# A change to a kernel

A Trainium2 kernel in raw Bass. Each change is traced through the code before it is run; then its result is given, and at the end why.

## The inputs

From the reference program:

~~~python
D_MODEL = 1024
BATCH = 1
SEQ = 512
DEPTH = 2
N_MIXERS = 2
N_RWKV = (DEPTH + 1) // 2
N_CONV = DEPTH // 2
RWKV_HEAD = 64
RWKV_HEADS = D_MODEL // RWKV_HEAD
D_DECAY_LORA = 64
D_AAA_LORA = 64
D_GATE_LORA = 128
N_LERP = 6
LNX_EPS = RWKV_HEAD * 1e-5
CONV_WIDTH = 31
CONV_LN_EPS = 1e-5
N_GROUPS = 4
EXPERTS_PER_GROUP = 8
N_EXPERTS = N_GROUPS * EXPERTS_PER_GROUP
TOP_K = 2
D_EXPERT = D_MODEL // 4
RMS_EPS = 1e-6
kernel_name = "hybrid_rwkv7_conformer_hmoe"
_drawn_inputs = setup_inputs
def setup_inputs(seed: int = 0) -> dict:
    key = jax.random.key(seed)
    ks = iter(jax.random.split(key, 64))
    D, f = D_MODEL, jnp.float32
    def nrm(shape, scale):
        return jax.random.normal(next(ks), shape, f) * scale
    def unif(shape, lo, hi):
        return jax.random.uniform(next(ks), shape, f, lo, hi)
    n_idx = jnp.arange(D, dtype=f) / (D - 1)
    w0_base = -7.0 + 5.0 * n_idx ** 0.9 + 0.5
    inp = {}
    inp["x"] = nrm((BATCH, SEQ, D), 1.0)
    inp["norm1_g"] = 1.0 + nrm((DEPTH, D), 0.02)
    inp["norm2_g"] = 1.0 + nrm((DEPTH, D), 0.02)
    inp["final_g"] = 1.0 + nrm((D,), 0.02)
    R = N_RWKV
    inp["rwkv_mu"] = unif((R, N_LERP, D), 0.0, 1.0)
    inp["rwkv_w_rkv"] = nrm((R, 3, D, D), D ** -0.5)
    inp["rwkv_w0"] = w0_base[None] + nrm((R, D), 0.1)
    inp["rwkv_w1"] = nrm((R, D, D_DECAY_LORA), D ** -0.5)
    inp["rwkv_w2"] = nrm((R, D_DECAY_LORA, D), 0.1 * D_DECAY_LORA ** -0.5)
    inp["rwkv_a0"] = nrm((R, D), 0.1)
    inp["rwkv_a1"] = nrm((R, D, D_AAA_LORA), D ** -0.5)
    inp["rwkv_a2"] = nrm((R, D_AAA_LORA, D), 0.1 * D_AAA_LORA ** -0.5)
    inp["rwkv_g1"] = nrm((R, D, D_GATE_LORA), D ** -0.5)
    inp["rwkv_g2"] = nrm((R, D_GATE_LORA, D), D_GATE_LORA ** -0.5)
    inp["rwkv_k_k"] = 0.85 + nrm((R, D), 0.02)
    inp["rwkv_k_a"] = 1.0 + nrm((R, D), 0.02)
    inp["rwkv_r_k"] = -0.04 + nrm((R, RWKV_HEADS, RWKV_HEAD), 0.02)
    inp["rwkv_ln_g"] = 1.0 + nrm((R, D), 0.02)
    inp["rwkv_ln_b"] = nrm((R, D), 0.02)
    inp["rwkv_w_o"] = nrm((R, D, D), D ** -0.5)
    Cn = N_CONV
    inp["conv_w_pw1"] = nrm((Cn, D, 2 * D), D ** -0.5)
    inp["conv_b_pw1"] = nrm((Cn, 2 * D), 0.02)
    inp["conv_w_dw"] = nrm((Cn, CONV_WIDTH, D), CONV_WIDTH ** -0.5)
    inp["conv_b_dw"] = nrm((Cn, D), 0.02)
    inp["conv_ln_g"] = 1.0 + nrm((Cn, D), 0.02)
    inp["conv_ln_b"] = nrm((Cn, D), 0.02)
    inp["conv_w_pw2"] = nrm((Cn, D, D), D ** -0.5)
    inp["conv_b_pw2"] = nrm((Cn, D), 0.02)
    inp["moe_w_group"] = nrm((DEPTH, D, N_GROUPS), D ** -0.5)
    inp["moe_b_group"] = nrm((DEPTH, N_GROUPS), 0.01)
    inp["moe_w_expert"] = nrm((DEPTH, D, N_EXPERTS), D ** -0.5)
    inp["moe_b_expert"] = nrm((DEPTH, N_EXPERTS), 0.01)
    inp["moe_w_gate"] = nrm((DEPTH, N_EXPERTS, D, D_EXPERT), D ** -0.5)
    inp["moe_w_up"] = nrm((DEPTH, N_EXPERTS, D, D_EXPERT), D ** -0.5)
    inp["moe_w_down"] = nrm((DEPTH, N_EXPERTS, D_EXPERT, D), D_EXPERT ** -0.5)
    return inp
def setup_inputs(seed=0):
    import zlib
    import numpy as np
    out = dict(_drawn_inputs(seed))
    spreads = {}
    factors = {'final_g': 3.004,
     'rwkv_w1': 3.97,
     'rwkv_w2': 3.971,
     'conv_b_pw1': 2.74,
     'conv_ln_b': 2.846,
     'conv_b_pw2': 3.231,
     'moe_b_expert': 2.922}
    for name, (base, spread) in spreads.items():
        noise = np.random.default_rng([zlib.crc32(name.encode()), seed]).standard_normal(out[name].shape)
        drawn = base * np.exp(spread * noise) if base else spread * noise
        out[name] = __import__('jax').numpy.asarray(drawn.astype(out[name].dtype))
    for name, factor in factors.items():
        out[name] = (out[name] * factor).astype(out[name].dtype)
    return out
~~~

## The kernel

This version passes the check below. Parts that the changes do not touch are left out, as marked.

~~~python
import numpy as np
import concourse.bass as bass
from concourse import mybir
from contextlib import ExitStack
D = 1024
T = 512
DEPTH = 2
P = 128
TT = T // P
C = D // P
N_EXP = 32
N_GRP = 4
# ... lines 13 to 23 left out
        self.tensor, self.at = tensor, start
    def take(self, *shape, parts=P):
        n = 1
        for s in shape:
            n *= s
        v = self.tensor[0:parts, self.at:self.at + n]
        self.at += n
        assert self.at <= self.tensor.shape[1], (self.at, self.tensor.shape)
        if len(shape) == 2:
            v = v.rearrange("p (a b) -> p a b", b=shape[1])
        if len(shape) == 3:
            v = v.rearrange("p (a b c) -> p a b c", b=shape[1], c=shape[2])
        return v
class Steps:
    def __init__(self, sem, n=0):
        self.sem, self.n = sem, n
    def done(self, ins):
# ... lines 41 to 43 left out
class Signal:
    def __init__(self, made, sem, at, per_trip):
        self.made, self.sem, self.at, self.per_trip = made, sem, at, per_trip
    def by(self, trip):
        return self.per_trip * trip + self.at
    def now(self):
        assert self.made[0] % self.per_trip == self.at - 1, self.at
        self.made[0] += 1
        return self.sem
def signals(sem, n):
    made = [0]
    return [Signal(made, sem, i + 1, n) for i in range(n)]
class Turn:
    def __init__(self, sem, before):
        self.sem, self.before = sem, before
    def by(self, n):
        return self.before + n
def bass_hybrid_rwkv7_conformer_hmoe(nc, a, out):
# ... lines 62 to 69 left out
    with ctx:
        def sb(name, shape, dt=fp32):
            return ctx.enter_context(nc.sbuf_tensor(name, shape, dt))
        def sem(name):
            return ctx.enter_context(nc.semaphore(name))
        h = sb("h", [P, TT, D])
        ident = sb("ident", [P, P])
        ones = sb("ones", [P, P])
        earlier = sb("earlier", [P, P])
        slot_of_col = sb("slot_of_col", [P, P])
        expert_iota = sb("expert_iota", [P, N_EXP])
        group_iota = sb("group_iota", [P, N_EXP])
        round_starts = sb("round_starts", [P, T // SLOTS - 1])
# ... lines 83 to 96 stand in the diff
        wg_rows = a["moe_w_gate"].rearrange("l e (p c) f -> (l e) p c f", p=P)
        wu_rows = a["moe_w_up"].rearrange("l e (p c) f -> (l e) p c f", p=P)
        wd_rows = a["moe_w_down"].rearrange("l e (k p) d -> (l e) p k d", p=P)
        top = Arena(big)
        ring = [dict(up=top.take(2, C, F_EXP), down=top.take(2, D)) for _ in range(RING)]
        stage_base = top.at
# ... lines 103 to 106 left out
        norm_squares = sem("norm_squares")
# ... lines 108 to 116 left out
        class Moe:
            def __init__(self, layer):
                m = Arena(big, stage_base)
                self.layer = layer
                self.n_params = 5
                self.g_row = m.take(D)
                self.w_route = m.take(C, N_GRP + N_EXP)
                self.b_route = m.take(N_GRP + N_EXP)
                self.ss, self.rstd = m.take(TT), m.take(TT)
                self.hn = [m.take(D) for _ in range(TT)]
                self.x = [m.take(D) for _ in range(2)]
                hnT_at = m.at
                self.hnT = m.take(C, T)
                self.dead_at_end = m.at
                over = Arena(big, hnT_at)
# ... lines 132 to 171 left out
                self.params_in = sem("moe_params_in" + s)
# ... lines 173 to 186 left out
                self.w_in = [sem(f"w_in{j}_" + s) for j in range(RING)]
# ... lines 188 to 236 left out
        def sp_moe_params(m, sp):
            i = m.layer
            with nc.allow_non_contiguous_dma("small router tables"):
                sp.dma_start(m.g_row, a["norm2_g"][i:i + 1, :].broadcast_to([P, D])).then_inc(m.params_in, 16)
                sp.dma_start(m.w_route[:, :, 0:N_GRP],
                             a["moe_w_group"][i].rearrange("(p c) g -> p c g", p=P)).then_inc(m.params_in, 16)
                sp.dma_start(m.w_route[:, :, N_GRP:],
                             a["moe_w_expert"][i].rearrange("(p c) g -> p c g", p=P)).then_inc(m.params_in, 16)
                sp.dma_start(m.b_route[:, 0:N_GRP],
                             a["moe_b_group"][i:i + 1, :].broadcast_to([P, N_GRP])).then_inc(m.params_in, 16)
                sp.dma_start(m.b_route[:, N_GRP:],
                             a["moe_b_expert"][i:i + 1, :].broadcast_to([P, N_EXP])).then_inc(m.params_in, 16)
        def sp_load_expert(m, sp, j, e):
            n = m.layer * N_EXP + e
            for src, dst in ((wg_rows, ring[j]["up"][:, 0]), (wu_rows, ring[j]["up"][:, 1]), (wd_rows, ring[j]["down"])):
                s = src[n:n + 1] if isinstance(n, int) else src[bass.ds(n, 1)]
                sp.dma_start(dst, s.rearrange("o p k f -> (o p) k f")).then_inc(m.w_in[j], 16)
        def sp_moe_weights(m, sp, first, then=lambda: None):
            for j, free in first:
                free()
                sp_load_expert(m, sp, j, j)
            with sp.Fori(1, NG) as g:
# ... lines 259 to 264 left out
            with sp.If(rounds > 1):
                with sp.Fori(1, rounds) as r:
                    with sp.Fori(0, NG) as g:
                        for j in range(RING):
                            sp.wait_ge(m.down_done, FREE2 + N_EXP * r + 4 * g + (j - 3))
                            sp_load_expert(m, sp, j, g * RING + j)
# ... lines 271 to 276 stand in the diff
                    act.wait_ge(m.squares.sem, m.squares.by(t))
                nc.scalar.activation(dump, h[:, t, :], ACT.Square, accum_out=m.ss[:, t:t + 1]).then_inc(m.squares.sem, 1)
            rstd = m.rstd[:, first:end]
            act.wait_ge(m.rstd_step.sem, m.rstd_step.by(3 * g + 1))
            nc.scalar.activation(rstd, rstd, ACT.Ln).then_inc(m.rstd_step.sem, 1)
            act.wait_ge(m.rstd_step.sem, m.rstd_step.by(3 * g + 2))
            nc.scalar.activation(rstd, rstd, ACT.Exp, scale=-0.5).then_inc(m.rstd_step.sem, 1)
        def act_norm(m, act, tile_ready, groups):
            def columns(g):
                for t in range(*groups[g]):
# ... lines 287 to 293 stand in the diff
                    columns(g - 1)
            columns(len(groups) - 1)
        def dve_norm(m, dve, tile_ready, groups):
            def rows(g):
                dve.wait_ge(m.rstd_step.sem, m.rstd_step.by(3 * g + 3))
                if g == 0:
                    dve.wait_ge(m.params_in, 16 * m.n_params)
                for t in range(*groups[g]):
                    if t >= len(m.hn):
                        dve.wait_ge(m.hnT_in_psum.sem, m.hnT_in_psum.by(t - len(m.hn) + 1))
                    nc.vector.scalar_tensor_tensor(out=m.hn[t % len(m.hn)], in0=h[:, t, :], scalar=m.rstd[:, t:t + 1],
                                                   in1=m.g_row, op0=ALU.mult, op1=ALU.mult).then_inc(m.hn_ready.sem, 1)
                    dve.wait_ge(m.hn_ready.sem, m.hn_ready.by(t + 1))
            for g, (first, end) in enumerate(groups):
                for t in range(first, end):
                    tile_ready(t)
                if g and groups is LAST_ALONE:
                    rows(g - 1)
                dve.wait_ge(m.squares.sem, m.squares.by(end))
                nc.vector.tensor_scalar(m.rstd[:, first:end], m.ss[:, first:end], 1.0 / D, RMS_EPS, ALU.mult,
                                        ALU.add).then_inc(m.rstd_step.sem, 1)
                if groups is not LAST_ALONE or end == TT:
# ... lines 316 to 327 stand in the diff
            for t in range(TT):
                pe_norm_columns(m, pe, t)
        def pe_logits(m, pe):
            pe.wait_ge(m.params_in, 16 * m.n_params)
            n = N_GRP + N_EXP
# ... lines 333 to 339 stand in the diff
            st = Steps(m.route)
            def step(ins):
                dve.wait_ge(m.route, st.done(ins))
            n = N_GRP + N_EXP
# ... lines 344 to 350 stand in the diff
                last = nc.vector.max(m.gmax[:, t, :], m.gl[:, t, :])
            step(last)
            for t in range(TT):
# ... lines 354 to 359 left out
            step(nc.vector.tensor_tensor(m.el, m.in_group, m.logits[:, :, N_GRP:], ALU.add))
# ... lines 361 to 372 left out
            step(nc.vector.tensor_tensor(m.gexp, m.logits[:, :, 0:N_GRP], m.gmax[:, :, 0:1].broadcast_to([P, TT, N_GRP]),
                                         ALU.subtract))
            step(nc.vector.tensor_tensor(m.ediff, m.emax[:, :, 1], m.emax[:, :, 0], ALU.subtract))
# ... lines 376 to 444 left out
        def pool_moe(m, pool):
# ... lines 446 to 456 left out
            for t in range(TT):
                pool.wait_ge(m.hn_ready.sem, m.hn_ready.by(t + 1))
                pool.dma_start(rows[m.layer][t * P:(t + 1) * P, :], m.hn[t]).then_inc(m.rows_stored, 16)
# ... lines 460 to 462 left out
            with pool.Fori(0, rounds) as r:
                pool.wait_ge(m.tables_ready, r + 1)
                pool.sem_inc(pool_tick)
                def gather(p, b, first=False):
# ... lines 467 to 470 left out
                    nc.gpsimd.tensor_copy(m.gather_now[:, b:b + 1].bitcast(i32),
                                          m.gather_at[:, bass.ds(p, 1)].bitcast(i32)).then_inc(m.gather_step, 1)
# ... lines 473 to 478 left out
                def scatter(g, j):
# ... lines 480 to 482 left out
                    nc.gpsimd.tensor_copy(m.scatter_now[:, j:j + 1].bitcast(i32),
                                          m.scatter_at[:, bass.ds(e, 1)].bitcast(i32)).then_inc(m.index_ready, 1)
# ... lines 485 to 511 left out
        def pe_moe(m, pe):
            rounds = load_rounds(m, pe)
            with pe.Fori(0, rounds) as r:
# ... lines 515 to 521 left out
                def gate_up(g, j):
# ... lines 523 to 525 left out
                    pe.wait_ge(m.w_in[j], 48 * NG * r + 48 * g + 48)
# ... lines 527 to 535 left out
                def down(g, j):
# ... lines 537 to 539 left out
                    nc.tensor.transpose(bank[3][:, 0:P], m.z[j % 2], ident[:]).then_inc(m.zT_in_psum, 1)
# ... lines 541 to 612 left out
        def dve_combine(m, dve, t):
            dve.wait_ge(m.back_in[t], 16)
            for k in range(2):
                if k:
                    dve.wait_ge(m.h_step, 2 * t + 1)
                nc.vector.scalar_tensor_tensor(out=h[:, t, :], in0=m.back[t][:, k * D:(k + 1) * D],
# ... lines 619 to 621 left out
        CH = 64
        HD = 64
        NCH = T // CH
        CP = NCH // 2
        PAIRS = D // P
        DECAY = float(np.exp(-0.5))
        N_VEC = 8
        W0, A0, KK, KA, RK, LNG, LNB, KA1 = range(N_VEC)
        class Rwkv:
            def __init__(self):
                m = Arena(big)
                self.layer = 0
                self.hnT = m.take(C, T)
                self.xr, self.xk, self.xv = (m.take(C, T) for _ in range(3))
                yg_at = big.shape[1] - PAIRS * T
# ... lines 637 to 643 stand in the diff
                self.pv = m.take(N_VEC)
                self.pt = m.take(2)
                self.wend = m.take(NCH)
                hn_at = m.at
                self.hn = [m.take(D) for _ in range(2)]
                self.lora1 = m.take(C, 2 * 64 + P)
                self.mu = m.take(6, C)
                self.ss, self.rstd = m.take(TT), m.take(TT)
# ... lines 652 to 657 left out
                self.block16 = m.take(CH)
                self.tmp_mask = m.take(CH)
                self.heads = m.take(P)
                self.head_mean = m.take(P)
# ... lines 662 to 670 stand in the diff
                (self.sig, self.a, self.cum, self.cprev, self.wc, self.winv, self.kraw, self.rraw, self.kk2, self.at,
                 self.kka, self.km, self.kt, self.rt, self.v) = (f.take(T) for _ in range(15))
                self.wprev, self.rs, self.kkn = self.cprev, self.kk2, self.kk2
                self.bt, self.k2, self.rk = self.kka, self.km, self.sig
# ... lines 675 to 677 left out
                dead = Arena(big, hn_at)
# ... lines 679 to 688 left out
                assert f.at <= yg_at
                self.yc = self.dr.rearrange("p h c t -> p (h c t)")[:, 0:T]
                self.y = self.dr.rearrange("p h c t -> p (h c t)")[:, T:2 * T]
                self.ysq = self.gi.rearrange("p b c t -> p (b c t)")
                self.yr = self.x1.rearrange("p h c t -> p (h c t)")[:, T:2 * T]
                self.wo = big[:, C * T:C * T + PAIRS * D].rearrange("p (q d) -> p q d", d=D)
# ... lines 695 to 707 stand in the diff
                (self.sig_ready, self.a_ready, self.kraw_ready, self.kk2_ready, self.rraw_ready, self.wc_ready,
                 self.winv_ready, self.wprev_ready, self.ln_ready, self.rs_ready, self.v_ready) = signals(sem("rwkv_prepared_scalar"), 11)
                (self.pv_ready, self.cum_ready, self.cprev_ready, self.km_ready, self.k2_ready, self.n2_ready,
                 self.kt_ready, self.kkn_ready, self.at_ready, self.kka_ready, self.bt_ready, self.rt_ready,
                 self.rk_ready) = signals(sem("rwkv_prepared_vector"), 13)
                (self.att_ps, self.btt_ps, self.ktt_ps, self.vt_ps, self.bonus_ps, self.ub_ps, self.lk_ps,
                 self.l_ps, self.u2_ps, self.l2_ps, self.u4_ps, self.v2_ps, self.l4_ps, self.lv_ps, self.v4_ps,
                 self.l8_ps, self.dt_ps, self.mm_ps, self.mt_ps, self.dr_ps, self.m2_ps, self.x1_ps, self.wz_ps,
                 self.rg_ps, self.z_ps, self.g_ps, self.y_ps) = signals(sem("rwkv_tensor_results"), 27)
                (self.mean_ps, self.var_ps) = signals(sem("rwkv_moments_in_psum"), 2)
                (self.att_ready, self.btt_ready, self.ktt_ready, self.vt_ready, self.l2_ready, self.u4_ready,
                 self.l4_ready, self.lv_ready, self.l8_ready, self.mm_ready, self.dr_ready, self.m2_ready,
                 self.g_ready, self.y_ready) = signals(sem("rwkv_scalar_results"), 14)
                (self.ysq_ready, self.yln_ready, self.yrstd) = signals(sem("rwkv_moments_scalar"), 3)
                (self.wend_ready, self.bv_ready, self.ud_ready, self.masked_ub, self.masked_lk, self.masked_l,
                 self.v1_ready, self.u2_ready, self.v2_ready, self.v4_ready, self.dt_ready, self.mt_ready,
                 self.x1_ready, self.wz_ready, self.gi_ready, self.rh_ready, self.pt_ready,
                 self.c1_ready) = signals(sem("rwkv_vector_results"), 18)
                (self.yc_ready, self.yn1_ready, self.yn2_ready) = signals(sem("rwkv_normed_vector"), 3)
        rw = Rwkv()
        pe_tick = sem("pe_tick")
        def pe_wait(pe, s, value):
            pe.wait_ge(s, value)
            pe.sem_inc(pe_tick)
        def pool_rwkv_masks(m, pool):
            st = Steps(const_step, pool_consts.n)
            def step(ins):
                pool.wait_ge(const_step, st.done(ins))
# ... lines 736 to 761 left out
            nc.gpsimd.tensor_tensor(m.l_out, m.l_out, m.l_in, ALU.subtract).then_inc(m.masks_ready, 1)
        def sp_rwkv(m, sp):
# ... lines 764 to 766 left out
            sp.dma_start(m.g_row, a["norm1_g"][0:1, :].broadcast_to([P, D])).then_inc(m.params_in, 16)
            with nc.allow_non_contiguous_dma("per-channel vectors"):
                sp.dma_start(m.mu, a["rwkv_mu"][i].rearrange("n (p c) -> p n c", p=P)).then_inc(m.params_in, 16)
                for n, src in ((W0, a["rwkv_w0"][i]), (A0, a["rwkv_a0"][i]), (KK, a["rwkv_k_k"][i]),
                               (KA, a["rwkv_k_a"][i]), (RK, a["rwkv_r_k"][i].rearrange("h n -> (h n)")),
                               (LNG, a["rwkv_ln_g"][i]), (LNB, a["rwkv_ln_b"][i])):
                    sp.dma_start(m.vec[:, n, :], src.rearrange("(q p) -> p q", p=P)).then_inc(m.vec_in, 16)
            col = 0
            for src, n in (("rwkv_w1", 64), ("rwkv_a1", 64), ("rwkv_g1", P)):
                sp.dma_start(m.lora1[:, :, col:col + n],
                             a[src][i].rearrange("(p c) n -> p c n", p=P)).then_inc(m.lora_in, 16)
                col += n
            w_rkv = a["rwkv_w_rkv"][i].rearrange("n (p c) d -> p n c d", p=P)
# ... lines 780 to 837 stand in the diff
            for hd in range(2):
                for cp in range(CP):
                    for par in range(2):
                        yield hd, cp, par
        def half(i):
            return slice(64 * i, 64 * i + 64)
        def two_banks(i, lo_, n):
            return psum[:, i * 512:(i + 2) * 512].rearrange("p (b n) -> p b n", b=2)[:, :, lo_:lo_ + n]
# ... lines 846 to 860 stand in the diff
                last.then_inc(m.k_ps.now(), 1)
        def pe_prepare_r(m, pe, q, c0, c1):
            if c0 == 0:
                pe_wait(pe, m.a_ready.sem, m.a_ready.by(q))
            last = project(m, 0, m.xr, 1, c0, c1)
            if c1 == C:
                last.then_inc(m.r_ps.now(), 1)
        def pe_prepare_norm(m, pe, q):
            pe_wait(pe, m.kk2_ready.sem, m.kk2_ready.by(q))
            nc.tensor.matmul(bank[0], m.heads, m.kk2, start=True, stop=True).then_inc(m.n2_ps.now(), 1)
        def pe_prepare_v(m, pe, q, c0, c1):
            if c0 == 0:
                pe_wait(pe, m.rraw_ready.sem, m.rraw_ready.by(q))
            last = project(m, 2, m.xv, 1, c0, c1)
            if c1 == C:
                last.then_inc(m.v_ps.now(), 1)
                pe_wait(pe, m.v_ps.sem, m.v_ps.by(q))
                pe.sem_inc(m.projected)
        def act_prepare_sigmoids(m, act, q):
            act.wait_ge(m.pv_ready.sem, m.pv_ready.by(q))
            act.wait_ge(m.w_ps.sem, m.w_ps.by(q))
            nc.scalar.activation(m.sig, bank[0], ACT.Sigmoid, bias=m.pv[:, W0:W0 + 1]).then_inc(m.sig_ready.now(), 1)
            act.wait_ge(m.a_ps.sem, m.a_ps.by(q))
            nc.scalar.activation(m.a, bank[1], ACT.Sigmoid, bias=m.pv[:, A0:A0 + 1]).then_inc(m.a_ready.now(), 1)
        def act_prepare_k(m, act, q):
            act.wait_ge(m.k_ps.sem, m.k_ps.by(q))
            nc.scalar.copy(m.kraw, bank[0]).then_inc(m.kraw_ready.now(), 1)
            nc.scalar.activation(m.kk2, bank[0], ACT.Square, scale=m.pv[:, KK:KK + 1]).then_inc(m.kk2_ready.now(), 1)
# ... lines 889 to 891 left out
        def act_prepare_decays(m, act, q):
            nc.scalar.preload_act_table_set("natural_log_exp_and_others")
# ... lines 894 to 913 left out
        def dve_prepare_decays(m, dve, q):
# ... lines 915 to 917 left out
            TTn(m.cprev, m.cum, m.sig, ALU.subtract).then_inc(m.cprev_ready.now(), 1)
        def dve_prepare_k(m, dve, q):
            dve_wait(dve, q, m.a_ready, m.pv_ready)
            TS(m.km, m.a, m.pv[:, KA:KA + 1], m.pv[:, KA1:KA1 + 1], ALU.mult, ALU.add).then_inc(m.km_ready.now(), 1)
# ... lines 922 to 926 left out
        def dve_prepare_rest(m, dve, q):
# ... lines 928 to 933 left out
            STT(out=m.at, in0=m.kkn, scalar=-1.0, in1=m.wprev, op0=ALU.mult, op1=ALU.mult).then_inc(m.at_ready.now(), 1)
# ... lines 935 to 942 left out
        def pe_moment_mean(m, pe, p, b):
            pe_wait(pe, m.y_ready.sem, m.y_ready.by(p))
            nc.tensor.matmul(bank[b], m.head_mean, m.y, start=True, stop=True).then_inc(m.mean_ps.now(), 1)
        def pe_moment_var(m, pe, p, b):
            pe_wait(pe, m.ysq_ready.sem, m.ysq_ready.by(p))
            nc.tensor.matmul(bank[b], m.head_mean, m.ysq, start=True, stop=True).then_inc(m.var_ps.now(), 1)
        def pe_rwkv_pair(m, pe, q, more, before):
            nq, p = q + 1, q - 1
            def wait(*results):
                for s in results:
                    pe_wait(pe, s.sem, s.by(q))
# ... lines 954 to 956 left out
            def flip(src, b, done):
                for i in range(CP):
                    last = nc.tensor.transpose(bank[b][:, i * P:(i + 1) * P], src[:, i * P:(i + 1) * P], ident[:])
                last.then_inc(done.now(), 1)
# ... lines 961 to 986 left out
            if before:
                pe_wait(pe, m.var_read, q)
            product(m.at, m.bt, 6, 0).then_inc(m.l_ps.now(), 1)
            if more:
                pe_prepare_k(m, pe, nq, 0, 4)
            def blocks(lhs, rhs, b, n=CH, lo_=0):
                for hd, cp, par in units():
                    o = bank[b] if n == CH else bank[b + hd]
                    at = (hd * CP + cp) * CH if n == CH else cp * 2 * CH + lo_
# ... lines 996 to 1014 left out
            else:
                pe.wait_ge(m.pair_done, PAIRS - 1)
                pe.wait_ge(m.wo_in, 16)
# ... lines 1018 to 1078 left out
            if more:
                pe_wait(pe, m.n2_ready.sem, m.n2_ready.by(nq))
            pe_wait(pe, m.g2_in, 16 * q + 16)
            nc.tensor.matmul(bank[0], m.w_g2, m.hid[:, 1, :], start=True, stop=True).then_inc(m.g_ps.now(), 1)
            wait(m.gi_ready, m.rh_ready)
            wait(m.z_ps)
            for c in range(NCH):
                cp, par = c // 2, c % 2
                pe_wait(pe, m.s_ready, NCH * q + c + 1)
                if c + 1 < NCH:
# ... lines 1089 to 1092 left out
                    last.then_inc(m.s_ps, 1)
# ... lines 1094 to 1107 left out
        def act_moment_square(m, act, p):
            act.wait_ge(m.yc_ready.sem, m.yc_ready.by(p))
            nc.scalar.activation(m.ysq, m.yc, ACT.Square).then_inc(m.ysq_ready.now(), 1)
        def act_moment_rstd(m, act, p):
            act.wait_ge(m.var_read, p + 1)
# ... lines 1113 to 1115 left out
        def act_rwkv_pair(m, act, q, more, before):
            nq, p = q + 1, q - 1
            def take(s, dst, src, done):
                act.wait_ge(s.sem, s.by(q))
                nc.scalar.copy(dst, src).then_inc(done.now(), 1)
# ... lines 1121 to 1144 left out
            for c in range(NCH - 1):
                cp, par = c // 2, c % 2
                act.wait_ge(m.s_ps, (NCH - 1) * q + c + 1)
                nc.scalar.activation(m.st[:, c + 1, :], bank[4 + par][:, cp * CH:(cp + 1) * CH], ACT.Copy,
                                     scale=m.wend[:, c:c + 1]).then_inc(m.s_ready, 1)
# ... lines 1150 to 1157 left out
        def dve_moment_centre(m, dve, p, b):
            dve.wait_ge(m.y_ready.sem, m.y_ready.by(p))
            dve.wait_ge(m.mean_ps.sem, m.mean_ps.by(p))
            TTn(m.yc, m.y, bank[b], ALU.subtract).then_inc(m.yc_ready.now(), 1)
        def dve_moment_var(m, dve, p, b):
            dve.wait_ge(m.var_ps.sem, m.var_ps.by(p))
            TS(m.yr, bank[b], 1.0, LNX_EPS, ALU.mult, ALU.add).then_inc(m.var_read, 1)
        def dve_moment_out(m, dve, p):
# ... lines 1166 to 1171 left out
            TTn(m.yg[:, bass.ds(p, 1), :].rearrange("p o t -> p (o t)"), m.yc, m.c1, ALU.add).then_inc(m.pair_done, 1)
        def dve_rwkv_pair(m, dve, q, more, before):
# ... lines 1174 to 1222 left out
            TTn(flat(m.x1), psum[:, 4 * 512:6 * 512], flat(m.dr), ALU.add).then_inc(m.x1_ready.now(), 1)
# ... lines 1224 to 1226 left out
            TTn(flat(m.wz), psum[:, 6 * 512:8 * 512], flat(m.x1), ALU.add).then_inc(m.wz_ready.now(), 1)
# ... lines 1228 to 1231 left out
            nc.vector.memset(m.st[:, 0, :], 0.0).then_inc(m.s_ready, 1)
# ... lines 1233 to 1240 left out
            if not more:
# ... lines 1242 to 1244 left out
                dve.wait_ge(m.pair_done, q + 1)
        def mix_add(src, wts, t, c, nh):
            return nc.tensor.matmul(bank[4 * (t % 2) + nh], src[:, c, t * P:(t + 1) * P],
                                    wts[:, nh * 512:(nh + 1) * 512], start=(c == 0), stop=(c == C - 1))
        def pe_mix_out(m, pe, src, wts, src_ready, after, begun=0):
            def add(t, c):
                for nh in range(2):
                    last = mix_add(src, wts[c], t, c, nh)
                if c == C - 1:
                    last.then_inc(m.mix_ps, 1)
# ... lines 1255 to 1267 left out
        def dve_mix(m, dve, t):
            dve.wait_ge(m.mix_ps, t + 1)
            b = 4 * (t % 2)
            nc.vector.tensor_tensor(h[:, t, :], psum[:, b * 512:(b + 2) * 512], h[:, t, :], ALU.add).then_inc(m.mixed, 1)
# ... lines 1272 to 1274 left out
            if t == 0:
                dve_mix(m, dve, 1)
            dve.wait_ge(m.mixed, t + 1)
        def pe_rwkv(m, pe):
# ... lines 1279 to 1293 stand in the diff
            pe_rwkv_pair(m, pe, PAIRS - 1, False, True)
            pe_mix_out(m, pe, m.yg, [m.wo[:, c] for c in range(C)], m.pair_done, moe[0], begun=PAIRS - 1)
# ... lines 1296 to 1302 stand in the diff
            act_prepare_norm(m, act, 0)
            act_prepare_v(m, act, 0)
            act_rwkv_pair(m, act, 0, True, False)
            for q in range(1, PAIRS - 1):
                act_rwkv_pair(m, act, q, True, True)
# ... lines 1308 to 1319 stand in the diff
            for q in range(1, PAIRS - 1):
                dve_rwkv_pair(m, dve, q, True, True)
            dve_rwkv_pair(m, dve, PAIRS - 1, False, True)
        PAD = TAPS - 1
        PE_TAPS = 5
        DVE_TAPS = TAPS - PE_TAPS
        B1A, B1B, BDW, CLG, CLB = range(5)
        CONV_RING = RING // 2
        def top_of_ring(places):
            return places * (2 * C * F_EXP + 2 * D)
        class Conv:
            def __init__(self):
                m = Arena(big, top_of_ring(CONV_RING))
                self.layer = 1
                self.n_params = 1
                self.w2 = m.take(C, D)
                first = Arena(conv_w1)
                self.w1 = [first.take(C, 2, P) for _ in range(2)]
                m.at = max(m.at, stage_base)
                self.hn = [m.take(D) for _ in range(2)]
                self.g_row = m.take(D)
                self.ss, self.rstd = m.take(TT), m.take(TT)
                self.vec = conv_vec[:].rearrange("p (n q) -> p n q", q=C)
                self.taps = conv_taps[:].rearrange("p (q k) -> p q k", k=TAPS)
                self.mean_of = m.take(P)
                self.hnT = m.take(C, T)
                assert m.at <= moe[0].dead_at_end
# ... lines 1347 to 1365 left out
        def sp_conv_w1(m, sp, q, b):
            w1 = a["conv_w_pw1"][0].rearrange("(p c) (u q n) -> p c u q n", p=P, u=2, n=P)
            for u in range(2):
                src = w1[:, :, u, q, :] if isinstance(q, int) else \
                    w1[:, :, u, bass.ds(q, 1), :].rearrange("p c o n -> p c (o n)")
                sp.dma_start(m.w1[b][:, :, u, :], src).then_inc(m.w1_in0 if b == 0 else m.w1_in1, 16)
        def sp_conv_vectors(m, sp):
            with nc.allow_non_contiguous_dma("per-channel vectors"):
                for n, src in ((B1A, a["conv_b_pw1"][0][0:D]), (B1B, a["conv_b_pw1"][0][D:2 * D]),
                               (BDW, a["conv_b_dw"][0]), (CLG, a["conv_ln_g"][0]), (CLB, a["conv_ln_b"][0])):
                    sp.dma_start(m.vec[:, n, :], src.rearrange("(q p) -> p q", p=P)).then_inc(m.vec_in, 16)
                for q in range(C):
                    sp.dma_start(m.taps[:, q, :],
                                 a["conv_w_dw"][0][:, q * P:(q + 1) * P].rearrange("k p -> p k")).then_inc(m.vec_in, 16)
        def sp_conv(m, sp, memory_free):
            memory_free()
            sp.dma_start(m.g_row, a["norm1_g"][1:2, :].broadcast_to([P, D])).then_inc(m.params_in, 16)
# ... lines 1383 to 1389 left out
            sp.dma_start(m.g_row, a["conv_b_pw2"][0:1, :].broadcast_to([P, D])).then_inc(m.bias_in, 16)
        def pool_conv(m, pool, memory_free):
# ... lines 1392 to 1394 left out
            nc.gpsimd.memset(m.mean_of, 1.0 / D).then_inc(m.mean_of_ready, 1)
            pool.sem_inc(m.gated, FREE2)
            pool.sem_inc(m.co_ready, FREE2)
        def pe_conv(m, pe):
            pe_norm(m, pe)
            pe.wait_ge(m.hnT_ready.sem, m.hnT_ready.by(2 * TT))
            def up(g, b):
                q = 2 * g + b
                pe_wait(pe, m.w1_in0 if b == 0 else m.w1_in1, 32 * g + 32)
                pe_wait(pe, m.gated, q + 1)
# ... lines 1405 to 1409 left out
            def last_taps(q, b):
                pe_wait(pe, m.gated, FREE2 + q + 1)
                pe_wait(pe, m.diag_ready, q + 1)
                pe_wait(pe, m.co_ready, q + 1)
                for k in range(PE_TAPS):
                    at = DVE_TAPS + k
# ... lines 1416 to 1439 left out
        def act_conv(m, act, tile_ready):
            act_norm(m, act, tile_ready, LAST_ALONE)
            act.wait_ge(m.vec_in, 16 * (5 + C))
            with act.Fori(0, C // 2) as g:
                for b in range(2):
# ... lines 1445 to 1447 left out
                    nc.scalar.activation(m.sig[b], bank[3 + 2 * b], ACT.Sigmoid,
                                         bias=m.vec[:, B1B, bass.ds(q, 1)]).then_inc(m.sig_ready, 1)
# ... lines 1450 to 1454 left out
            for q in range(C):
# ... lines 1456 to 1458 left out
                nc.scalar.activation(m.sq[q % 2], m.co[:, q, :], ACT.Square).then_inc(m.sq_ready, 1)
# ... lines 1460 to 1463 left out
            for q in range(C):
                act.wait_ge(m.normed_, q + 1)
                nc.scalar.activation(m.co[:, q, :], m.co[:, q, :], ACT.Silu, bias=m.vec[:, CLB, q:q + 1],
                                     scale=m.vec[:, CLG, q:q + 1]).then_inc(m.act_ready, 1)
        def dve_conv(m, dve, tile_ready):
            dve_norm(m, dve, tile_ready, LAST_ALONE)
            dve.wait_ge(m.vec_in, 16 * (5 + C))
# ... lines 1471 to 1505 left out
            for q in range(C):
                nc.vector.tensor_tensor(m.co[:, q, :], m.co[:, q, :], m.mean, ALU.subtract).then_inc(m.centred, 1)
# ... lines 1508 to 1517 left out
        class Final:
            def __init__(self):
# ... lines 1520 to 1525 left out
                self.params_in, self.stored = sem("final_params_in"), sem("final_stored")
        fin = Final()
        @block.sync
        def _(sp):
            sp_rwkv(rw, sp)
            def pairs_done():
                sp.wait_ge(rw.pair_done, PAIRS)
# ... lines 1533 to 1547 left out
            sp.dma_start(fin.g_row, a["final_g"].rearrange("(o d) -> o d", o=1).broadcast_to([P, D])
                         ).then_inc(fin.params_in, 16)
            out_tiles = out.rearrange("b (t p) d -> (b t) p d", p=P)
            for t in range(TT):
                sp.wait_ge(fin.hn_ready.sem, fin.hn_ready.by(t + 1))
                sp.dma_start(out_tiles[t], fin.hn[t]).then_inc(fin.stored, 16)
# ... lines 1554 to 1613 left out
~~~

## The check

Each version is built for the chip and then run in the instruction-level simulator with its race detector on. The run must end, and the outputs must be finite and agree with the reference within bounds. A version can fail by a data race, a semaphore race, a deadlock, NaN or inf, wrong values, a read of memory that it has not written, or a refusal by the build. The simulator fills memory that was never written with NaN and refuses most reads of bytes that still belong to an earlier tile.

## Change 1, to the kernel above

~~~diff
--- before.py
+++ after.py
@@ -83,14 +83,14 @@
         token_code = sb("token_code", [P, TT, 2])
         token_number = sb("token_number", [P, TT])
         half_shift = sb("half_shift", [P, 1])
-        big = sb("big", [P, 43852])
+        big = sb("big", [P, 43980])
         TAPS = a["conv_w_dw"].shape[1]
         conv_w1 = sb("conv_w1", [P, 2 * C * 2 * P])
         conv_vec = sb("conv_vec", [P, 5 * C])
         conv_taps = sb("conv_taps", [P, C * TAPS])
         psum = ctx.enter_context(nc.psum_tensor("psum", [P, 8 * 512], fp32))
         bank = [psum[:, i * 512:(i + 1) * 512] for i in range(8)]
-        NORM_BANKS = (6, 7)
+        NORM_BANKS = ((6, 7), (2, 3))
         dump = psum[:, 2 * 512:4 * 512]
         chosen = [nc.dram_tensor(f"chosen{i}", [T * 4, D // 2], fp32, kind="Internal").ap() for i in range(DEPTH)]
         rows = [nc.dram_tensor(f"rows{i}", [T, D], fp32, kind="Internal").ap() for i in range(DEPTH)]
@@ -271,6 +271,8 @@
             return rounds
         def act_norm_rows(m, act, tile_ready, groups, g):
             first, end = groups[g]
+            if g == 0:
+                nc.scalar.preload_act_table_set("natural_log_exp_and_others")
             for t in range(first, end):
                 tile_ready(t)
                 if t:
@@ -287,7 +289,8 @@
                     act.wait_ge(m.hnT_in_psum.sem, m.hnT_in_psum.by(t + 1))
                     for half in range(2):
                         nc.scalar.copy(m.hnT[:, 4 * half:4 * half + 4, t * P:(t + 1) * P],
-                                       bank[NORM_BANKS[half]].rearrange("p (c t) -> p c t", t=P)).then_inc(m.hnT_ready.sem, 1)
+                                       bank[NORM_BANKS[t % 2][half]].rearrange("p (c t) -> p c t", t=P)
+                                       ).then_inc(m.hnT_ready.sem, 1)
             for g in range(len(groups)):
                 act_norm_rows(m, act, tile_ready, groups, g)
                 if g:
@@ -316,12 +319,12 @@
                     rows(g)
         def pe_norm_columns(m, pe, t):
             pe.wait_ge(m.hn_ready.sem, m.hn_ready.by(t + 1))
-            if t:
-                pe.wait_ge(m.hnT_ready.sem, m.hnT_ready.by(2 * t))
+            if t >= 2:
+                pe.wait_ge(m.hnT_ready.sem, m.hnT_ready.by(2 * t - 2))
             rows = m.hn[t % len(m.hn)].rearrange("p (f c) -> p c f", c=C)
             for c in range(C):
-                last = nc.tensor.transpose(bank[NORM_BANKS[c // 4]][:, (c % 4) * P:(c % 4 + 1) * P], rows[:, c, :],
-                                           ident[:])
+                last = nc.tensor.transpose(bank[NORM_BANKS[t % 2][c // 4]][:, (c % 4) * P:(c % 4 + 1) * P],
+                                           rows[:, c, :], ident[:])
             last.then_inc(m.hnT_in_psum.sem, 1)
         def pe_norm(m, pe):
             pe.wait_ge(consts_ready, 2)
@@ -333,7 +336,7 @@
             for t in range(TT):
                 pe.wait_ge(m.hnT_ready.sem, m.hnT_ready.by(2 * t + 2))
                 for c in range(C):
-                    last = nc.tensor.matmul(bank[2][:, t * n:(t + 1) * n], m.hnT[:, c, t * P:(t + 1) * P],
+                    last = nc.tensor.matmul(bank[0][:, t * n:(t + 1) * n], m.hnT[:, c, t * P:(t + 1) * P],
                                             m.w_route[:, c, :], start=(c == 0), stop=(c == C - 1))
             last.then_inc(m.logits_in_psum, 1)
         def dve_route(m, dve):
@@ -344,7 +347,7 @@
             dve.wait_ge(consts_ready, 2)
             step(nc.vector.memset(m.gl, -3.0e38))
             dve.wait_ge(m.logits_in_psum, 1)
-            step(nc.vector.tensor_tensor(m.logits, bank[2][:, 0:TT * n].rearrange("p (t n) -> p t n", n=n),
+            step(nc.vector.tensor_tensor(m.logits, bank[0][:, 0:TT * n].rearrange("p (t n) -> p t n", n=n),
                                          m.b_route.unsqueeze(1).broadcast_to([P, TT, n]), ALU.add))
             step(nc.vector.tensor_copy(m.gl[:, :, 0:N_GRP], m.logits[:, :, 0:N_GRP]))
             for t in range(TT):
@@ -637,7 +640,7 @@
                 self.yg = big[:, yg_at:].rearrange("p (q t) -> p q t", t=T)
                 assert yg_at >= moe[0].dead_at_end
                 self.w = m.take(3, C, P)
-                self.w_lora = m.take(P)
+                self.w_lora = m.take(2, P)
                 self.w_g2 = m.take(P)
                 self.hid = m.take(2, T)
                 self.vec = m.take(N_VEC, PAIRS)
@@ -662,9 +665,9 @@
                 tiles = m.at
                 t = Arena(big, tiles)
                 self.g_row = big[:, tiles + D:tiles + 2 * D]
-                self.xx = big[:, tiles + 2 * D:tiles + 2 * D + C * T].rearrange("p (c t) -> p c t", t=T)
+                self.xx = big[:, tiles + 6 * D:tiles + 6 * D + C * T].rearrange("p (c t) -> p c t", t=T)
                 self.xw = self.yg
-                self.xa = big[:, tiles + 6 * D:tiles + 6 * D + C * T].rearrange("p (c t) -> p c t", t=T)
+                self.xa = big[:, tiles + 2 * D:tiles + 2 * D + C * T].rearrange("p (c t) -> p c t", t=T)
                 self.xg_ = self.xv
                 f = Arena(big, tiles)
                 lo = Arena(big, 0)
@@ -695,13 +698,12 @@
                 self.n_params = 2
                 (self.squares, self.rstd_step, self.hn_ready, self.hnT_in_psum, self.hnT_ready) = norm_turns(0)
                 (self.params_in, self.masks_ready, self.vec_in, self.vec_ready, self.lora_in,
-                 self.w_in, self.g2_in, self.var_read, self.projected, self.s_ps, self.s_ready, self.pair_done,
+                 self.w_in, self.lora2_in, self.g2_in, self.var_read, self.projected, self.s_ps, self.s_ready, self.pair_done,
                  self.wo_in, self.mix_ps, self.mixed) = (sem("rwkv_" + n) for n in (
                     "params_in masks_ready vec_in "
-                    "vec_ready lora_in w_in g2_in var_read projected s_ps s_ready pair_done wo_in mix_ps "
+                    "vec_ready lora_in w_in lora2_in g2_in var_read projected s_ps s_ready pair_done wo_in mix_ps "
                     "mixed").split())
-                (self.xx_ready, self.xw_ready, self.xa_ready, self.xg_ready, self.xk_ready, self.xr_ready,
-                 self.xv_ready) = signals(sem("rwkv_lerps"), 7)
+                self.xx_ready, self.lerped = sem("rwkv_xx_ready"), sem("rwkv_lerped")
                 (self.hw_in_psum, self.ha_in_psum, self.hg_in_psum) = signals(sem("rwkv_hidden_in_psum"), 3)
                 (self.hw_ready, self.ha_ready, self.hg_ready) = signals(sem("rwkv_hidden"), 3)
                 (self.w_ps, self.a_ps, self.k_ps, self.r_ps, self.n2_ps, self.v_ps) = signals(sem("rwkv_prepared_tensor"), 6)
@@ -780,58 +782,66 @@
             def load_pair(q):
                 for n in range(3):
                     sp.dma_start(m.w[:, n], w_rkv[:, n, :, bass.ds(q * P, P)]).then_inc(m.w_in, 16)
+            def load_lora(q, b):
                 for n, src in enumerate(("rwkv_w2", "rwkv_a2")):
-                    sp.dma_start(m.w_lora[64 * n:64 * n + 64], a[src][i][:, bass.ds(q * P, P)]).then_inc(m.w_in, 16)
+                    sp.dma_start(m.w_lora[64 * n:64 * n + 64, b], a[src][i][:, bass.ds(q * P, P)]).then_inc(m.lora2_in, 16)
             def load_g2(q):
                 sp.dma_start(m.w_g2, a["rwkv_g2"][i][:, bass.ds(q * P, P)]).then_inc(m.g2_in, 16)
+            load_lora(0, 0)
             load_pair(0)
             load_g2(0)
+            sp.wait_ge(m.a_ps.sem, m.a_ps.by(0))
+            load_lora(1, 1)
             sp.wait_ge(m.projected, 1)
             load_pair(1)
             sp_conv_vectors(cv, sp)
-            with sp.Fori(1, PAIRS - 1) as q:
+            for q in range(1, PAIRS - 1):
                 sp.wait_ge(m.g_ps.sem, m.g_ps.by(q - 1))
                 load_g2(q)
+                sp.wait_ge(m.a_ps.sem, m.a_ps.by(q))
+                load_lora(q + 1, (q + 1) % 2)
                 sp.wait_ge(m.projected, q + 1)
                 load_pair(q + 1)
             sp.wait_ge(m.g_ps.sem, m.g_ps.by(PAIRS - 2))
             load_g2(PAIRS - 1)
             sp.wait_ge(m.projected, PAIRS)
             sp.dma_start(m.wo, a["rwkv_w_o"][i].rearrange("(q p) d -> p q d", p=P)).then_inc(m.wo_in, 16)
-        def dve_rwkv_lerps(m, dve):
-            dve.wait_ge(m.hnT_ready.sem, m.hnT_ready.by(2 * TT))
+        LERPED = {n: (at, step) for n, at, step in ((1, 1, 2), (4, 2, 2), (5, 2 * C + 1, 1), (2, 3 * C + 1, 1),
+                                                    (0, 4 * C + 1, 1), (3, 5 * C + 1, 1))}
+        def lerped(n, c):
+            at, step = LERPED[n]
+            return at + step * c
+        def dve_rwkv_differences(m, dve):
+            dve.wait_ge(m.hnT_ready.sem, m.hnT_ready.by(2))
             nc.vector.tensor_scalar(m.xx[:, :, 0:1], m.hnT[:, :, 0:1], -1.0, None, ALU.mult)
-            nc.vector.tensor_tensor(m.xx[:, :, 1:T], m.hnT[:, :, 0:T - 1], m.hnT[:, :, 1:T],
-                                    ALU.subtract).then_inc(m.xx_ready.now(), 1)
-            dve.wait_ge(m.xx_ready.sem, m.xx_ready.by(0))
-            for out_, n, s in ((m.xw, 1, m.xw_ready), (m.xa, 4, m.xa_ready), (m.xg_, 5, m.xg_ready),
-                               (m.xk, 2, m.xk_ready), (m.xr, 0, m.xr_ready), (m.xv, 3, m.xv_ready)):
-                if n == 3:
-                    dve.wait_ge(m.hg_in_psum.sem, m.hg_in_psum.by(0))
-                for c in range(C):
-                    last = nc.vector.scalar_tensor_tensor(out=out_[:, c, :], in0=m.xx[:, c, :],
-                                                          scalar=m.mu[:, n, c:c + 1], in1=m.hnT[:, c, :],
-                                                          op0=ALU.mult, op1=ALU.add)
-                last.then_inc(s.now(), 1)
-            dve.wait_ge(m.vec_in, 16 * 7)
-            nc.vector.tensor_scalar(m.vec[:, KA1, :], m.vec[:, KA, :], -1.0, 1.0, ALU.mult, ALU.add).then_inc(m.vec_ready, 1)
+            for t in range(TT):
+                first, end = max(t * P, 1), (t + 1) * P
+                dve.wait_ge(m.hnT_ready.sem, m.hnT_ready.by(2 * t + 2))
+                nc.vector.tensor_tensor(m.xx[:, :, first:end], m.hnT[:, :, first - 1:end - 1], m.hnT[:, :, first:end],
+                                        ALU.subtract).then_inc(m.xx_ready, 1)
+            dve.wait_ge(m.xx_ready, TT)
+        def dve_rwkv_lerp(m, dve, out_, n, c):
+            nc.vector.scalar_tensor_tensor(out=out_[:, c, :], in0=m.xx[:, c, :], scalar=m.mu[:, n, c:c + 1],
+                                           in1=m.hnT[:, c, :], op0=ALU.mult, op1=ALU.add).then_inc(m.lerped, 1)
         def pe_rwkv_hidden(m, pe):
             pe.wait_ge(m.lora_in, 48)
-            col = 0
-            for x, rows, s, done, o in ((m.xw, 64, m.xw_ready, m.hw_in_psum, bank[2][0:64]),
-                                        (m.xa, 64, m.xa_ready, m.ha_in_psum, bank[3][64:P]),
-                                        (m.xg_, P, m.xg_ready, m.hg_in_psum, bank[4])):
-                pe.wait_ge(s.sem, s.by(0))
-                for c in range(C):
-                    last = nc.tensor.matmul(o, m.lora1[:, c, col:col + rows], x[:, c, :], start=(c == 0),
-                                            stop=(c == C - 1))
-                last.then_inc(done.now(), 1)
-                col += rows
+            for c in range(C):
+                pe.wait_ge(m.lerped, lerped(1, c))
+                hw = nc.tensor.matmul(bank[2][0:64], m.lora1[:, c, 0:64], m.xw[:, c, :], start=(c == 0), stop=(c == C - 1))
+                pe.wait_ge(m.lerped, lerped(4, c))
+                ha = nc.tensor.matmul(bank[3][64:P], m.lora1[:, c, 64:P], m.xa[:, c, :], start=(c == 0), stop=(c == C - 1))
+            hw.then_inc(m.hw_in_psum.now(), 1)
+            ha.then_inc(m.ha_in_psum.now(), 1)
+            for c in range(C):
+                pe.wait_ge(m.lerped, lerped(5, c))
+                last = nc.tensor.matmul(bank[4], m.lora1[:, c, P:2 * P], m.xg_[:, c, :], start=(c == 0), stop=(c == C - 1))
+            last.then_inc(m.hg_in_psum.now(), 1)
         def act_rwkv_hidden(m, act):
             act.wait_ge(m.hw_in_psum.sem, m.hw_in_psum.by(0))
             nc.scalar.activation(m.hid[0:64, 0, :], bank[2][0:64, :], ACT.Tanh).then_inc(m.hw_ready.now(), 1)
             act.wait_ge(m.ha_in_psum.sem, m.ha_in_psum.by(0))
             nc.scalar.copy(m.hid[64:P, 0, :], bank[3][64:P, :]).then_inc(m.ha_ready.now(), 1)
+            act_prepare_sigmoids(m, act, 0)
             act.wait_ge(m.hg_in_psum.sem, m.hg_in_psum.by(0))
             nc.scalar.activation(m.hid[:, 1, :], bank[4], ACT.Sigmoid).then_inc(m.hg_ready.now(), 1)
         def units():
@@ -846,15 +856,16 @@
         def flat(x):
             return x.rearrange("p a b c -> p (a b c)") if len(x.shape) == 4 else x.rearrange("p a b -> p (a b)")
         def pe_prepare_low_rank(m, pe, q):
-            pe_wait(pe, m.w_in, 80 * q + 80)
-            nc.tensor.matmul(bank[0], m.w_lora[0:64], m.hid[0:64, 0, :], start=True, stop=True).then_inc(m.w_ps.now(), 1)
-            nc.tensor.matmul(bank[1], m.w_lora[64:P], m.hid[64:P, 0, :], start=True, stop=True).then_inc(m.a_ps.now(), 1)
+            pe_wait(pe, m.lora2_in, 32 * q + 32)
+            nc.tensor.matmul(bank[0], m.w_lora[0:64, q % 2], m.hid[0:64, 0, :], start=True, stop=True).then_inc(m.w_ps.now(), 1)
+            nc.tensor.matmul(bank[1], m.w_lora[64:P, q % 2], m.hid[64:P, 0, :], start=True, stop=True).then_inc(m.a_ps.now(), 1)
         def project(m, n, x, b, c0, c1):
             for c in range(c0, c1):
                 last = nc.tensor.matmul(bank[b], m.w[:, n, c, :], x[:, c, :], start=(c == 0), stop=(c == C - 1))
             return last
         def pe_prepare_k(m, pe, q, c0, c1):
             if c0 == 0:
+                pe_wait(pe, m.w_in, 48 * q + 48)
                 pe_wait(pe, m.sig_ready.sem, m.sig_ready.by(q))
             last = project(m, 1, m.xk, 0, c0, c1)
             if c1 == C:
@@ -1279,15 +1290,18 @@
             pe_norm(m, pe)
             pe_rwkv_hidden(m, pe)
             pe.wait_ge(m.masks_ready, 1)
-            pe.wait_ge(m.hg_ready.sem, m.hg_ready.by(0))
-            pe.wait_ge(m.xk_ready.sem, m.xk_ready.by(0))
+            pe.wait_ge(m.ha_ready.sem, m.ha_ready.by(0))
             pe_prepare_low_rank(m, pe, 0)
-            pe_prepare_k(m, pe, 0, 0, C)
-            pe.wait_ge(m.xr_ready.sem, m.xr_ready.by(0))
-            pe_prepare_r(m, pe, 0, 0, C)
+            for c in range(C):
+                pe.wait_ge(m.lerped, lerped(2, c))
+                pe_prepare_k(m, pe, 0, c, c + 1)
+            for c in range(C):
+                pe.wait_ge(m.lerped, lerped(0, c))
+                pe_prepare_r(m, pe, 0, c, c + 1)
             pe_prepare_norm(m, pe, 0)
-            pe.wait_ge(m.xv_ready.sem, m.xv_ready.by(0))
-            pe_prepare_v(m, pe, 0, 0, C)
+            for c in range(C):
+                pe.wait_ge(m.lerped, lerped(3, c))
+                pe_prepare_v(m, pe, 0, c, c + 1)
             pe_rwkv_pair(m, pe, 0, True, False)
             for q in range(1, PAIRS - 1):
                 pe_rwkv_pair(m, pe, q, True, True)
@@ -1296,7 +1310,6 @@
         def act_rwkv(m, act):
             act_norm(m, act, lambda t: act.wait_ge(h_in[t], 16), ALL_TILES)
             act_rwkv_hidden(m, act)
-            act_prepare_sigmoids(m, act, 0)
             act_prepare_k(m, act, 0)
             act_prepare_r(m, act, 0)
             act_prepare_decays(m, act, 0)
@@ -1308,12 +1321,28 @@
             act_rwkv_pair(m, act, PAIRS - 1, False, True)
         def dve_rwkv(m, dve):
             dve_norm(m, dve, lambda t: dve.wait_ge(h_in[t], 16), ALL_TILES)
-            dve_rwkv_lerps(m, dve)
-            dve.wait_ge(m.masks_ready, 1)
+            dve_rwkv_differences(m, dve)
+            dve.wait_ge(m.params_in, 16 * m.n_params)
+            for c in range(C):
+                dve_rwkv_lerp(m, dve, m.xw, 1, c)
+                dve_rwkv_lerp(m, dve, m.xa, 4, c)
+            dve.wait_ge(m.vec_in, 16 * 7)
+            nc.vector.tensor_scalar(m.vec[:, KA1, :], m.vec[:, KA, :], -1.0, 1.0, ALU.mult, ALU.add).then_inc(m.vec_ready, 1)
             dve.wait_ge(m.vec_ready, 1)
             dve_prepare_vectors(m, dve, 0)
+            for c in range(C):
+                dve_rwkv_lerp(m, dve, m.xg_, 5, c)
+            for c in range(C):
+                dve_rwkv_lerp(m, dve, m.xk, 2, c)
+            for c in range(C):
+                dve_rwkv_lerp(m, dve, m.xr, 0, c)
+            dve.wait_ge(m.masks_ready, 1)
             dve_prepare_decays(m, dve, 0)
             dve_prepare_k(m, dve, 0)
+            dve.wait_ge(m.hg_in_psum.sem, m.hg_in_psum.by(0))
+            for c in range(C):
+                dve_rwkv_lerp(m, dve, m.xv, 3, c)
+            dve.wait_ge(m.lerped, lerped(3, C - 1))
             dve_prepare_norm(m, dve, 0)
             dve_prepare_rest(m, dve, 0)
             dve_rwkv_pair(m, dve, 0, True, False)
~~~

### Trace

1. The hunks, in the diff's order.
 - `big` grows by 128 floats. `NORM_BANKS` becomes `((6, 7), (2, 3))`. The unchanged line `dump = psum[:, 2 * 512:4 * 512]` stands beside it.
 - `act_norm_rows` gains a table preload. `act_norm` and `pe_norm_columns` choose banks by `t % 2`, and the PE wait becomes `2 * t - 2` from t = 2.
 - Logits move from bank 2 to bank 0, both writer and reader.
 - `w_lora` becomes two buffers on the new semaphore `lora2_in`. `xx` and `xa` swap places.
 - The seven lerp signals become `xx_ready` and `lerped`. The SP loop is unrolled in Python.
 - Lerps, hidden matmuls and the first projections go chunk by chunk. `act_prepare_sigmoids(0)` moves before the gate sigmoid. The DVE prologue is reordered.

2. Space, in bytes per partition. `h` 16384, four [P, P] tables 2048, two iotas 256, token tables and shift 52, `big` 43980*4 = 175920, `conv_w1` 16384, `conv_vec` 160, `conv_taps` 992. The sum is 212196 plus a few words of `round_starts`. About 208 KiB is 212992, so several hundred bytes remain, small paddings included. `self.w_lora = m.take(2, P)` adds exactly the 128 floats. No other SBUF tensor is visible.

3. Alternating norm banks, PE against the ACT copies. t=0 writes 6,7; t=1 writes 2,3; t=2 writes 6,7 after `hnT_ready.by(2)`, which is both copies of t=0; t=3 writes 2,3 after `by(4)`, both copies of t=1. Reuse of each pair is ordered after its readers. The copies read `bank[NORM_BANKS[t % 2][half]]`, the same pair.

4. Who else touches banks 2 and 3 during a norm? `nc.scalar.activation(dump, h[:, t, :], ACT.Square, ...)` writes all 1024 columns, both banks, once per tile. Before the change the transposes stayed in 6,7. The question is whether every Square comes before the first odd-tile transpose.
 With `ALL_TILES`, whose definition is left out, a single group 0..4 would put all Squares before the rstd steps. `rows` waits for `m.rstd_step.by(3 * g + 3)`, so hn and the transposes would follow every Square. RWKV's norm would then be ordered.

5. The conv norm uses `LAST_ALONE`. Its definition is left out too, but its name and the branch `if g and groups is LAST_ALONE: rows(g - 1)` give groups (0,3) and (3,4).
 ACT: Squares 0, 1, 2 into dump, then Ln and Exp, with `rstd_step` at 3. Then `act_norm_rows(..., 1)`: `tile_ready(3)`, the wait `squares.by(3)`, Square of tile 3 into banks 2,3. Only afterwards does it reach `columns(0)`.
 DVE: at g=1 it does `tile_ready(3)`, then `rows(0)`. That waits for `rstd_step` at 3 and writes hn for t=0 and t=1; t=2 additionally waits for `hnT_in_psum.by(1)`, a PE event. Its wait `squares.by(end)`, with end=4, comes after `rows(0)`.
 PE: t=0 after `hn_ready.by(1)` into 6,7. t=1 waits for `hn_ready.by(2)` alone, since `if t >= 2` skips the other wait, and writes `bank[2]` and `bank[3]`.

6. Is there a path from Square(3) to the transposes of t=1? Their ancestors are hn(1), Exp of group 0 and DVE's tile 3 readiness. Square(3) comes after that Exp on ACT, and no wait in this chain names `squares.by(4)`.
 The opposite order is not forced either: ACT waits for `hnT_in_psum.by(2)` only in `columns(0)`, after Square(3). The `tile_ready(3)` calls order the availability of h, not dump.
 So ACT writes all 128 partitions of banks 2,3 while PE may write the same cells. The Trainium skill's PSUM page names a TensorE write with a ScalarE write in one bank and quadrant a collision, without arbitration. If Square lands last, hnT for tile 1 receives squares of tile 3. This is a real unordered pair, at the same addresses.
 Likely timing, Square about as long as the first hn row, may keep the accesses apart, but it supplies no order.

7. Logits in bank 0. For the mixer's output, banks 0,1 and 4,5 are read by `dve_mix` before h feeds the norm. Before `pe_logits`, PE waits in `pe_norm_columns` for every hn row, the last of which depends on all h tiles. Writer and reader both name bank 0.

8. Lerp counts. DVE issues xw and xa alternating: 1,2,...,15,16. xg gives 17..24, xk 25..32, xr 33..40, xv 41..48. `LERPED` gives 1+2c, 2+2c, 17+c, 25+c, 33+c, 41+c. First, middle and last values agree. One engine makes all increments. The vector work between them increments other semaphores.

9. Swapped `xx` and `xa`. With base `tiles`, sig and a occupy 0..D, cum and cprev D..2D, wc through km 2D..6D (the new xa), kt, rt and v 6D..7.5D (the new xx). Early sig and a touch neither xx nor xa. km waits for `a_ready`, which follows the xa matmuls through `ha_ready`. v follows `v_ps`, whose matmuls need the xv lerps; kt and rt follow `dve.wait_ge(m.lerped, lerped(3, C - 1))`. The xv lerp over xg is held by `hg_in_psum`. All these overlays have an order.

10. Differences. Tile t reads hnT columns through t*P-1 and its own after `hnT_ready.by(2t+2)`. The slices run 1..128, 128..256, ..., 384..512, all of equal length on both sides. Four increments satisfy `wait_ge(m.xx_ready, TT)`.

11. Low-rank buffers. Load q+1 goes to `(q + 1) % 2`, last read by pair q-1, and waits for `a_ps.by(q)`. Counts are 32 per pair against `32 * q + 32`. `w_in` falls to 48 per pair, matching `48 * q + 48` at c0 = 0. At q=1 SP waits for g_ps of pair 0; the low-rank work for pair 1 precedes it, because the g matmul follows the wait on `n2_ready.by(nq)`. No cycle appears.

12. The removed `hg_ready` wait. The g matmul reads `hid[:, 1]`; PE earlier waits for `kk2_ready` in `pe_prepare_norm`, and ACT, strict FIFO, issues kk2 after the gate sigmoid. ACT's early sigmoids need only `w_ps` and `a_ps`, which need `hw_ready` and `ha_ready`, both already made. No deadlock there.

13. Weighing. The pair in steps 5 and 6 is met in the conv norm on every schedule as an absence of order, and values go wrong only on some schedules. The remaining doubt is the unseen definition of `LAST_ALONE` and the left-out ready callbacks. The forecast is a report from the race detector on PSUM banks 2 and 3, between Square of tile 3 into `dump` and the transposes of tile 1.

Verdict before the run: it fails with a data race (chance of passing: 10 in 100).

### Result

The version failed with a data race.

~~~text
PsumBankConflict: PSUM bank conflict (core 0): Activation WRITE(psum) and the earlier PE WRITE(psum) both use PSUM bank 2, partitions 0-31, and nothing orders them: the earlier instruction is PE instruction #4188 and engine Activation is only synchronized with PE instructions through #4184.
Prior Instruction I-9465 :  PE Matmult out=[dt.float32@psum_set+1408:[[4096, 128], [1, 128]]] in=[dt.float32@ident_set:[[128, 128], [1, 128]], dt.float32@big_set+26959:[[43980, 128], [8, 128]]] start_tensor_calc=True stop_tensor_calc=True is_transpose=True tile_size=(128, 128) tile_position=(0, 0) 
Current Instruction I-1938 : ACT Activation wait:S[norm_squares]>=6 out=[dt.float32@psum_set+1024:[[4096, 128], [1, 1024]], dt.float32@big_set+25926:[[43980, 128], [1, 1]]] in=[dt.float32@h_set+2048:[[4096, 128], [1, 1024]], 0, 1, 0] func=ActivationFunctionType.Square  update:S[norm_squares]++1
~~~

## Trying a fix

Steps 4 to 6 hold for the conv norm, but the message shows another norm. `h_set+2048` is tile 2, and `norm_squares` >= 6 is `squares.by(2)` with 4 before it: the first MoE's norm. Its `ss[2]` lies at 25926; the PE operand 26959 is column 3 of `m.hn[1]`. So the Square of tile 2 writes `dump`, banks 2 and 3, while the transpose of tile 1 writes bank 2 (1408 = 1024 + 3 * 128). `NORM_BANKS = ((6, 7), (2, 3))` set this off. The mixer holds 0, 1, 4 and 5, so no PSUM pair is free. MoE squares need another target: `m.hn[t]`, unused until the normed row. A wait there could deadlock on mixing; the two-row norms can wait for all Squares instead.

~~~diff
--- before.py
+++ after.py
@@ -278,5 +278,6 @@
                 if t:
                     act.wait_ge(m.squares.sem, m.squares.by(t))
-                nc.scalar.activation(dump, h[:, t, :], ACT.Square, accum_out=m.ss[:, t:t + 1]).then_inc(m.squares.sem, 1)
+                squared = m.hn[t] if isinstance(m, Moe) else dump
+                nc.scalar.activation(squared, h[:, t, :], ACT.Square, accum_out=m.ss[:, t:t + 1]).then_inc(m.squares.sem, 1)
             rstd = m.rstd[:, first:end]
             act.wait_ge(m.rstd_step.sem, m.rstd_step.by(3 * g + 1))
@@ -320,4 +321,6 @@
         def pe_norm_columns(m, pe, t):
             pe.wait_ge(m.hn_ready.sem, m.hn_ready.by(t + 1))
+            if t == 1 and not isinstance(m, Moe):
+                pe.wait_ge(m.squares.sem, m.squares.by(TT))
             if t >= 2:
                 pe.wait_ge(m.hnT_ready.sem, m.hnT_ready.by(2 * t - 2))
~~~

MoE Squares leave PSUM, and each target is overwritten only after the `rstd_step` chain. In the RWKV and conv norms tile 1 now follows all four Squares; those need no transpose beyond tile 0, so no cycle is seen. No space or increment is added. The risks are an earlier write into `m.hn`, whose bytes overlay conv's `g_row` and RWKV temporaries with partly unprinted readers, and a later fault of the large change that the first one hid. Chance of passing: 73 in 100.

The patched version passed the check.

The run confirms that the reported pair is gone, and the check met no second fault behind it; the patched version was not run on a chip. The patch cures it: MoE Squares leave PSUM, and in conv tile 1 waits for every Square. That gives up the overlap of conv's first odd-tile transposes with the last Square. No run tested the `t == 1` wait alone. The distance from `ss` to `m.hn[1]` follows from the printed `take` calls; the absolute address, through `RING` and `F_EXP`, and the deadlock on mixing rest on left-out lines.

## Why change 1 failed

The deciding rule is the message's, matched by the Trainium skill's PSUM page: a TensorE write and a ScalarE write in one bank and quadrant collide without arbitration, so overlap on a chip does harm (not run). Such a pair needs an order, separate banks or separate quadrants, or one of the two writes taken out of PSUM; `dump` and the transposes cover all 128 partitions, so here separate quadrants will not do. The kernel before the change kept all norm transposes in 6 and 7, away from `dump`, and so needed no order against the Squares.

The trace in hindsight. The verdict was right, and the forecast named the right banks. Steps 4 and 6 decided it: `dump` against odd-tile transposes in banks 2 and 3, with no order.

Step 13 is false in "between Square of tile 3 into `dump` and the transposes of tile 1": the reported Square is that of tile 2, in the earlier `moe[0]` norm, which steps 4 to 6 left out. Step 12 is false in "need only `w_ps` and `a_ps`": `act_prepare_sigmoids` first waits for `m.pv_ready`, which DVE signals. Its conclusion of no deadlock there stands, since the patched version keeps that order and passes.

Steps 4 and 5 rested on the unprinted `ALL_TILES` and `LAST_ALONE`. The conv pair remains likely and unreported. In the patched version it has an order, since PE waits for `squares.by(TT)` before the transposes of tile 1. The result does not settle the left-out group definitions.

To carry over. When a change adds PSUM banks to a rotated transpose target, list every read or write of those banks by another engine, scratch outputs such as `dump` included, and test the order for each class that shares the helper, not one only.
